# Two residual blocks with spatial gating, convolution, attention, output projection and normalisation

A Trainium2 kernel in raw Bass, and a series of changes to it. Each change is traced through the code, then its result is given.

The kernel gives each engine a `Queue`, and `Queue.do` makes that engine wait on the semaphore tokens it is handed before it issues the instruction, which bumps a semaphore if `do` is given one. Most rotating SBUF buffers come from `Ring` objects: `take` returns a slot with the release tokens recorded for it, and empties that list. In the attention phase `step` pipelines 16 × 8 (row tile, head) units through `scores`, `exps`, `turn1`, `rest1` and `gather`; `finish` then normalises and gates one row tile into `Y`. The next phase transposes `yab` and `Y`, multiplies by the split output weights, adds the scaled residual and applies a layer norm, and the second block is built from similar stages. `phase_end` makes all queues wait for every semaphore count that has grown since the last phase.

## The inputs

The reference program's inputs, by name, type and shape:

~~~text
x: float32 [1, 2048, 1024]
ln_in_g: float32 [1024]
ln_in_b: float32 [1024]
w_in: float32 [1, 1024, 2816]
gmlp_ln_g: float32 [1, 256]
gmlp_ln_b: float32 [1, 256]
w_spatial: float32 [1, 4, 128, 128]
b_spatial: float32 [1, 4, 128]
conv_w: float32 [1, 31, 256]
conv_b: float32 [1, 256]
conv_ln_g: float32 [1, 256]
conv_ln_b: float32 [1, 256]
attn_sink: float32 [1, 8]
rel_bias: float32 [32, 8]
w_out: float32 [1, 1024, 1024]
post_ln_g: float32 [1, 1024]
post_ln_b: float32 [1, 1024]
norm_pre_g_2: float32 [1024]
w_in_2: float32 [1024, 4096]
conv_w_2: float32 [3, 256]
w_out_2: float32 [1024, 1024]
norm_post_g_2: float32 [1024]
~~~

## The kernel

This version passes the check below. Parts that the changes do not touch are left out, as marked.

~~~python
import concourse.bass as bass
from concourse import mybir
F32 = mybir.dt.float32
FR = mybir.dt.float32r
FH = mybir.dt.float16
BF = mybir.dt.bfloat16
ALU = mybir.AluOpType
ACT = mybir.ActivationFunctionType
S, D = 2048, 1024
NT = S // 128
NEG = -1e30
LN_EPS = 1e-5
RMS_EPS = 1e-6
DEEPNORM = 2 ** 0.25
PATTERNS = (1, 4, 16)
PSCALE = 1024.0
class Sem:
    def __init__(self, nc, ctx, name):
        self.h = ctx.enter_context(nc.semaphore(name))
        self.n = 0
    def bump(self, k):
        self.n += k
        return (self, self.n)
# ... lines 24 to 31 left out
class Queue:
    def __init__(self, eng):
        self.eng = eng
        self.seen = {}
    def wait(self, *after):
        for sem, n in flat(after):
            if self.seen.get(sem, 0) < n:
                self.seen[sem] = n
                self.eng.wait_ge(sem.h, n)
    def do(self, fn, *after, sem=None, by=1):
        self.wait(*after)
        ins = fn(self.eng)
        if sem is None:
            return None
        ins.then_inc(sem.h, by)
        return sem.bump(by)
class Ring:
    def __init__(self, bufs, sems=None):
        self.bufs, self.sems = bufs, sems
        self.free = [[] for _ in bufs]
        self.i = -1
    def take(self):
        self.i = (self.i + 1) % len(self.bufs)
        free, self.free[self.i] = self.free[self.i], []
        return self.i, self.bufs[self.i], free
def two_block_program(nc, A, out, ctx, stack):
# ... lines 58 to 60 left out
    def sem(name):
        s = Sem(nc, ctx, name)
        sems.append(s)
        return s
    def scratch(name, shape, dt=F32):
        return nc.dram_tensor("scr_" + name, shape, dt, kind="Internal").ap()
    def f(ap):
        return ap.bitcast(F32)
# ... lines 69 to 74 left out
    def slots(name, n):
        if name not in slot_sems:
            slot_sems[name] = [sem(f"dma_{name}{i}") for i in range(n)]
        return slot_sems[name]
    marked = {}
    def phase_end():
        new = [(s, s.n) for s in sems if s.n > marked.get(s, 0)]
        for s, n in new:
            marked[s] = n
        for q in queues:
            q.wait(new)
    def sb(name, shape, dt=F32, scope=ctx):
        return scope.enter_context(nc.sbuf_tensor(name, shape, dt))
    banks = [ctx.enter_context(nc.psum_tensor(f"bank{i}", [128, 512], F32)) for i in range(8)]
    bank_free = [[] for _ in range(8)]
    class Banks:
        def __init__(self, ids):
            self.ids, self.i = ids, -1
        def take(self):
            self.i = (self.i + 1) % len(self.ids)
            b = self.ids[self.i]
            free, bank_free[b] = bank_free[b], []
            return b, banks[b], free
    def copy_hi(q):
        return (lambda e, o, i: e.activation(o, i, ACT.Copy)) if q is act else (lambda e, o, i: e.tensor_copy(o, i))
# ... lines 100 to 111 left out
    def load_constants(group, pairs):
        for dst, src in pairs:
            sp.do(lambda e: e.dma_start(dst, src, allow_slow_non_contiguous=True), sem=group, by=16)
        return (group, group.n)
    def first_constants():
        return load_constants(m_first, [(ident[:], A["c_ident"]), (gT[:], A["ln_in_g"].rearrange("(t p) -> p t", p=128)),
                                        (bT[:], A["ln_in_b"].rearrange("(t p) -> p t", p=128))])
# ... lines 119 to 128 left out
    def rsqrt(dst, var, eps, after):
        n = dst.shape[-1]
        t = dve.do(lambda e: e.tensor_scalar(dst, var, eps, None, ALU.add), after, sem=d_st)
        return pool.do(lambda e: e.tensor_tensor(dst, dst, power[:, 0:n], ALU.pow), t, t_power, sem=g_pw)
    class Norm:
        def __init__(self, tag, scope, src, gain, bias, t_gain, hi, lo, keep):
            self.t_gain = t_gain
            self.src, self.gain, self.bias, self.hi, self.lo, self.keep = src, gain, bias, hi, lo, keep
# ... lines 137 to 141 left out
            self.applied = None
        def fetch(self, g):
            tiles = []
            for t in range(4):
                i, x, free = self.xs.take()
                r = (4 * g + t) * 128
                tiles.append((i, x, sp.do(lambda e: e.dma_start(x[:], self.src[r:r + 128, :]), free, sem=self.xs.sems[i], by=16)))
            self.fetched = tiles
# ... lines 150 to 176 left out
        def turn(self, g, bk):
            hi, lo, cols = self.hi, self.lo, slice(512 * g, 512 * g + 512)
            for k in range(8):
                b, bank, bfree = bk.take()
                pe.wait(self.applied, bfree, t_first)
                for t in range(4):
                    t_tr = pe.do(lambda e: e.transpose(bank[:, 128 * t:128 * t + 128], self.tiles[t][1][:, 128 * k:128 * k + 128], ident[:]),
                                 sem=p_tr if t == 3 else None)
                j, xb, ffree = self.xf.take()
                kw = dict(bias=self.bias[:, k:k + 1]) if self.bias is not None else {}
                t_f = act.do(lambda e: e.activation(xb[:], bank[:], ACT.Identity, scale=self.gain[:, k:k + 1], **kw), t_tr, ffree, self.t_gain, sem=a_ev)
                bank_free[b] = [t_f]
                t_hi = act.do(lambda e: e.activation(hi[:, k, cols], xb[:], ACT.Copy), t_f, sem=a_hi)
                t_lo = dve.do(lambda e: e.tensor_tensor(lo[:, k, cols], xb[:], f(hi[:, k, cols]), ALU.subtract), t_hi, sem=d_lo)
                self.xf.free[j] = [t_lo]
            for i, x in self.tiles:
                self.xs.free[i] = [t_tr]
            return t_lo
    class Weights:
        def __init__(self, tag, scope, w, n=2, width=256):
            self.w = w.rearrange("(t p) n -> p t n", p=128)
            self.raw = Ring([sb(f"{tag}r{i}", [128, 8, width], scope=scope) for i in range(n)], slots("w", 2))
            self.hi = Ring([sb(f"{tag}h{i}", [128, 8, width], FR, scope=scope) for i in range(2)])
            self.lo = [sb(f"{tag}l{i}", [128, 8, width], FR, scope=scope) for i in range(2)]
        def load(self, cols, fast=False):
            i, raw, free = self.raw.take()
            at = 0
# ... lines 204 to 223 left out
    class Dense:
        def __init__(self, weights, xh, xl, bk):
            self.w, self.xh, self.xl, self.bk, self.loaded = weights, xh, xl, bk, []
        def load(self, chunk, fast=False):
            self.loaded.append((chunk, self.w.load(chunk[0], fast)))
        def group(self, chunk, w, g, ready=None):
            (cols, kind, evacuate), (j, wh, wl, t_w) = chunk, w
            xh, xl = self.xh, self.xl
            pe.wait(t_w, ready)
            steps = {"f": ("f0", "f1"), "n": ("n0", "n1"), "fv": ("f0", "v")}[kind]
            for step in steps:
                b, bank, bfree = self.bk.take()
                pe.wait(bfree)
                if step[0] == "f":
                    u = int(step[1])
# ... lines 239 to 282 left out
    def flat_list(x):
        return list(flat(x if isinstance(x, list) else [x]))
    class Stage:
        def __init__(self, tag, scope, n=3, t=2, halves=True):
            self.f = Ring([sb(f"{tag}s{i}", [128, 512], scope=scope) for i in range(n)], slots("sf", 4))
            halves = 2 if halves else 0
            self.h = Ring([sb(f"{tag}sh{i}", [128, 512], FR, scope=scope) for i in range(halves)], slots("sh", 2))
            self.l = Ring([sb(f"{tag}sl{i}", [128, 512], FR, scope=scope) for i in range(halves)], slots("sl", 2))
            self.t = Ring([sb(f"{tag}st{i}", [128, 512], scope=scope) for i in range(t)])
        def store(self, ring, i, buf, dst, src, after):
            t = sp.do(lambda e: e.dma_start(dst, src), after, sem=ring.sems[i], by=16)
            ring.free[i] = [t]
        def natural(self, dst, c, i):
            return dst[256 * i:256 * i + 256, c:c + 256].rearrange("(u p) c -> p u c", p=128)
# ... lines 297 to 304 left out
        def silu2(self, dst_of):
# ... lines 306 to 314 left out
            return evacuate
        def split(self, src, scale, t, hi_dst, lo_dst, shape=None):
            k, hb, hfree = self.h.take()
            l, lb, lfree = self.l.take()
# ... lines 319 to 326 left out
        def __init__(self, tag, scope, tiles, heads, ones=False):
            self.nt, self.nh, self.ones = tiles, heads, ones
            self.o = Ring([sb(f"{tag}vo{i}", [128, tiles, heads, 194 if ones else 192], BF, scope=scope) for i in range(2)], slots("vo", 2))
            self.t_one = [pool.do(lambda e: e.memset(o[:, :, :, 64:66], 1.0), sem=g_el) for o in self.o.bufs] if ones else None
            self.r = Ring([sb(f"{tag}vr{i}", [128, 512], scope=scope) for i in range(2)])
# ... lines 332 to 334 left out
            def part(m):
                at = 64 * m + (2 if self.ones and m else 0)
                return o[:, :, :, at:at + 64]
            def view(x):
                return x.rearrange("p (t h d) -> p t h d", t=self.nt, h=self.nh)
# ... lines 340 to 359 left out
    AU, AV, AG, BA, BB, BG, CQ, CK, CV, CG = 0, 256, 512, 768, 1024, 1280, 1536, 2048, 2176, 2304
    with stack() as sc:
# ... lines 362 to 368 left out
        def some_late(n):
            for _ in range(min(n, len(late))):
                late.pop(0)()
# ... lines 372 to 374 left out
            def q_evac(p0):
                def evacuate(bank, i, t):
                    r = 128 * (p0 + i // 4)
                    c = 512 * (i % 4)
                    return stg.split(bank[:], -0.125, t, qh[r:r + 128, c:c + 512], ql[r:r + 128, c:c + 512])
                return evacuate
# ... lines 381 to 397 left out
        with stack() as s2:
# ... lines 399 to 401 left out
            def nat(dst, c):
                return lambda i: (stg.natural(dst, c, i), True)
# ... lines 404 to 467 left out
                def both(bank, i, t):
                    r = evacuate(bank, i, t)
                    some_late(2)
                    next(bias_on, None)
                    return r
                return both
            def ug_chunk(c):
                def evacuate(bank, i, t):
# ... lines 476 to 482 left out
                    t1 = act.do(lambda e: e.activation(uu, view[:, :, 0:128], ACT.Gelu_apprx_tanh), sem=a_ev)
                    t2 = dve.do(lambda e: e.scalar_tensor_tensor(th, th, 1.0, view[:, :, 128:256], ALU.add, ALU.mult), t1, sem=d_ev)
                    t3 = dve.do(lambda e: e.scalar_tensor_tensor(o, th, 0.5, uu, ALU.mult, ALU.mult), t2, free, sem=d_ev)
                    stg.t.free[k] = [t3]
                    stg.store(stg.f, j, buf, ug[256 * i:256 * i + 256, 128 * c:128 * c + 128].rearrange("(u p) c -> p u c", p=128), o, t3)
                    return t2
                return evacuate
            conv0[2] = conv_chunk(0)
            av = [[(AV, 256)], "n", None]
            chunks = [conv0,
                      ([(CG, 256)], "n", with_late(stg.silu2(nat(scg, 0)))), ([(BG, 256)], "n", with_late(stg.silu2(nat(sbg, 0)))),
                      ([(BA + 128, 128), (BB + 128, 128)], "f", conv_chunk(1)),
                      ([(AU, 128), (AG, 128)], "n", with_late(ug_chunk(0))), ([(AU + 128, 128), (AG + 128, 128)], "n", with_late(ug_chunk(1)))]
            mm.run(chunks, av)
            some_late(99)
            phase_end()
        with stack() as s2:
            stg = Stage("s5", s2, n=2, halves=False)
            ld = slots("ld", 8)
            vbuf = Ring([sb(f"mv{i}", [128, 2, 256], scope=s2) for i in range(3)])
            cbuf = Ring([sb("mc", [128, 2, 256], scope=s2)])
            vh, vl = sb("mvh", [128, 2, 256], FR, scope=s2), sb("mvl", [128, 2, 256], FR, scope=s2)
            sgate = Ring([sb("mu", [128, 2, 256], scope=s2)], slots("mu", 1))
            cgate = Ring([sb(f"mg{i}", [128, 2, 256], scope=s2) for i in range(2)], slots("mg", 2))
            ycol = Ring([sb(f"my{i}", [128, 2, 256], scope=s2) for i in range(1)], slots("my", 1))
            small = Ring([[sb(f"m{n}{i}", [128, 2, w], scope=s2) for n, w in (("st", 6), ("mv", 2), ("rs", 1))] for i in range(4)])
            ws = sb("ws", [128, 4, 128], scope=s2)
            wsh, wsl = sb("wsh", [128, 4, 128], FR, scope=s2), sb("wsl", [128, 4, 128], FR, scope=s2)
            rows_ = {n: sb("row" + n, [128, 256], scope=s2) for n in ("ag", "ab", "cg", "cb")}
            t_ws = sp.do(lambda e: e.dma_start(ws[:], A["w_spatial"][0].rearrange("h i j -> i h j")), sem=ld[0], by=16)
            for n, a in (("ag", "gmlp_ln_g"), ("ab", "gmlp_ln_b"), ("cg", "conv_ln_g"), ("cb", "conv_ln_b")):
                t_rows = sp.do(lambda e: e.dma_start(rows_[n][:], A[a][0].partition_broadcast(128)), sem=ld[1], by=16)
            tasks, spatial_free, spatial_w = [], [], []
            def tasks_on():
# ... lines 517 to 521 left out
            def with_tasks(evacuate, start=None):
# ... lines 523 to 528 left out
                return both
            def moments(src, after):
                k, (st, mv, rs), free = small.take()
                for u in range(2):
                    t = dve.do(lambda e: e.bn_stats(st[:, u, :], src[:, u, :]), after, free, sem=d_st)
                for u in range(2):
                    t = dve.do(lambda e: e.bn_aggr(mv[:, u, :], st[:, u, :]), t, sem=d_st)
                return k, mv, rs, rsqrt(rs[:, :, 0], mv[:, :, 1], LN_EPS, t)
            def normalise(dst, src, m, after):
                k, mv, rs, t_r = m
                for u in range(2):
                    t = dve.do(lambda e: e.tensor_scalar(dst[:, u, :], src[:, u, :], mv[:, u, 0:1], rs[:, u, :], ALU.subtract, ALU.mult),
                               t_r, after, sem=d_ev)
                small.free[k] = [t]
                return t
            def affine(v, gain, shift, after):
                wide = [128, 2, 256]
                t = pool.do(lambda e: e.tensor_tensor(v[:], v[:], rows_[gain][:].unsqueeze(1).to_broadcast(wide), ALU.mult), after, t_rows, sem=g_el)
                return pool.do(lambda e: e.tensor_tensor(v[:], v[:], rows_[shift][:].unsqueeze(1).to_broadcast(wide), ALU.add), t, sem=g_el)
            def spatial_weights():
                yield
                b, bank, bfree = mm.bk.take()
                pe.wait(bfree, t_ws)
                for h in range(4):
                    t = pe.do(lambda e: e.transpose(bank[:, 128 * h:128 * h + 128], ws[:, h, :], ident[:]), sem=p_tr if h == 3 else None)
# ... lines 554 to 556 left out
                bank_free[b] = [t2]
                spatial_w.append(t2)
            def spatial(i, k, v, t_v):
                rows = slice(256 * i, 256 * i + 256)
                m = moments(v, t_v)
                yield
                t = normalise(v, v, m, None)
                t = affine(v, "ag", "ab", t)
                yield
                n, g, gfree = sgate.take()
                t_g = sp.do(lambda e: e.dma_start(g[:], ug[rows, :].rearrange("(u p) c -> p u c", p=128)), gfree, sem=sgate.sems[n], by=16)
                t_h = act.do(lambda e: e.activation(vh[:], v[:], ACT.Copy), t, spatial_free, sem=a_hi)
                t_l = dve.do(lambda e: e.tensor_tensor(vl[:], v[:], f(vh[:]), ALU.subtract), t_h, spatial_free, sem=d_lo)
                vbuf.free[k] = [t_l]
                yield
                b, bank, bfree = mm.bk.take()
                pe.wait(bfree, t_l, spatial_w)
                for h in range(4):
                    hs = slice(64 * h, 64 * h + 64)
                    t = products(bank[:, 128 * h:128 * h + 128], lambda _: (wsh[:, h, :], wsl[:, h, :]), lambda _: (vh[:, :, hs], vl[:, :, hs]), 1, p_mm)
                spatial_free[:] = [t]
                for h in range(4):
                    hs = slice(64 * h, 64 * h + 64)
                    t2 = dve.do(lambda e: e.scalar_tensor_tensor(
                        g[:, :, hs], bank[:, 128 * h:128 * h + 128].rearrange("p (u d) -> p u d", u=2), bs[:, h:h + 1], g[:, :, hs], ALU.add, ALU.mult),
                        t, t_g, sem=d_ev)
                bank_free[b] = [t2]
                sgate.free[n] = [sp.do(lambda e: e.dma_start(yab[rows, 0:256].rearrange("(u p) c -> p u c", p=128), g[:]), t2, sem=sgate.sems[n], by=16)]
            def conv_branch(i):
                j, y, yfree = ycol.take()
                rows = slice(256 * i, 256 * i + 256)
                t_y = sp.do(lambda e: e.dma_start(y[:], ycv[:, rows].rearrange("(c p) s -> p c s", p=128)), yfree, sem=ycol.sems[j], by=16)
                n, g, gfree = cgate.take()
                t_g = sp.do(lambda e: e.dma_start(g[:], sbg[rows, :].rearrange("(u p) c -> p u c", p=128)), gfree, sem=cgate.sems[n], by=16)
                yield
                b, bank, bfree = mm.bk.take()
                pe.wait(bfree, t_y)
                for q in range(4):
                    u, c = q // 2, q % 2
                    t = pe.do(lambda e: e.transpose(bank[:, 128 * q:128 * q + 128], y[:, c, 128 * u:128 * u + 128], ident[:]), sem=p_tr if q == 3 else None)
                ycol.free[j] = [t]
                view = bank[:].rearrange("p (u c) -> p u c", u=2)
                m = moments(view, t)
                k, v, vfree = cbuf.take()
                t = normalise(v, view, m, vfree)
                bank_free[b] = [t]
                t = affine(v, "cg", "cb", t)
                yield
                l, tb, tfree = stg.t.take()
                th = tb[:].rearrange("p (u c) -> p u c", u=2)
                t = act.do(lambda e: e.activation(th, v[:], ACT.Tanh, scale=0.5), t, tfree, sem=a_ev)
                t1 = dve.do(lambda e: e.scalar_tensor_tensor(v[:], th, 1.0, v[:], ALU.add, ALU.mult), t, sem=d_ev)
                stg.t.free[l] = [t1]
                t1 = dve.do(lambda e: e.scalar_tensor_tensor(g[:], v[:], 0.25, g[:], ALU.mult, ALU.mult), t1, t_g, sem=d_ev)
                cbuf.free[k] = [t1]
                cgate.free[n] = [sp.do(lambda e: e.dma_start(yab[rows, 256:512].rearrange("(u p) c -> p u c", p=128), g[:]), t1, sem=cgate.sems[n], by=16)]
            def av_evac(bank, i, t):
                k, v, free = vbuf.take()
                t1 = act.do(lambda e: e.activation(v[:].rearrange("p u c -> p (u c)"), bank[:], ACT.Gelu_apprx_tanh), t, free, sem=a_ev)
                tasks.append(spatial(i, k, v, t1))
                return t1
            def nat5(dst, c):
                return lambda i: (stg.natural(dst, c, i), True)
            av[2] = with_tasks(av_evac, lambda i: conv_branch(i - 4) if i >= 4 else None)
            tasks.append(spatial_weights())
# ... lines 622 to 625 left out
    with stack() as s1:
        Y = sb("Y", [128, NT, 512], scope=s1)
# ... lines 628 to 636 left out
            def load_next(self, ok):
                if ok:
                    for _ in range(self.bufs):
                        self.load()
# ... lines 641 to 656 left out
        with stack() as sc:
# ... lines 658 to 668 left out
            wo = OutWeights("wo", sc, A["w_out"][0], 128, 1)
            def load_queries(g):
                i, buf, free = qring.take()
                cols = slice(512 * g, 512 * g + 512)
                for hh in range(2):
                    for r in range(2):
                        src = (qh, ql)[hh ^ r][:, cols].rearrange("(j h p) s -> h p j s", h=2, p=64)[hh]
                        t_q = sp.do(lambda e: e.dma_start(f(buf[hh][64 * r:64 * r + 64, :, :]), src), free, sem=qring.sems[i], by=16)
                return (i, buf, t_q)
# ... lines 678 to 690 left out
            wo_split = wo.split(wo_hi, wo_lo, pool, g_w, pool, g_w)
            t_ns = dve.do(lambda e: e.tensor_scalar(nsink[:], sink[:], -1.0, None, ALU.mult), sem=d_nm)
            sbk, tbk, obk = Banks([0, 1, 2, 3]), Banks([4, 5]), Banks([6, 7])
            def scores(n, h, qs):
                lo_t, hi_t = max(n - 1, 0), min(n + 2, NT)
                w = 128 * (hi_t - lo_t)
                off = 128 * (lo_t - n + 1)
                hh, j = h // 4, h % 4
                q, pp = qs["buf"][hh], slice(64 * hh, 64 * hh + 64)
                b, bank, bfree = sbk.take()
                pe.wait(qs["t"], t_k[0:(hi_t + 3) // 4], bfree)
                qc, kc = slice(128 * (n % 4), 128 * (n % 4) + 128), slice(128 * lo_t, 128 * lo_t + w)
                pe.do(lambda e: e.matmul(bank[:, 0:w], q[:, j, qc], kT[hh][:, kc], start=True, stop=False))
                t = pe.do(lambda e: e.matmul(bank[:, 0:w], q[pp, j, qc], kT[2][pp, kc], start=False, stop=True), sem=p_s)
                qs["last"] = t
                m_ = qs["mx"]
                i, sm, free = smr.take()
                t2 = dve.do(lambda e: e.tensor_tensor_reduce(
                    sm[:, 0:w], bank[:, 0:w], bias[:, h, off:off + w], 1.0, nsink[:, h:h + 1], ALU.add, ALU.min, m_[:, 0, h:h + 1]),
                    t, t_ns, t_bias[h], free, qs["mxfree"], sem=d_mx)
                bank_free[b] = [t2]
                return {"n": n, "h": h, "t0": lo_t, "nk": hi_t - lo_t, "w": w, "qs": qs, "sm": (i, sm), "t_sm": t2}
            def exps(u):
                w, h, qs, (i, sm) = u["w"], u["h"], u["qs"], u["sm"]
                m_ = qs["mx"]
                k, pb, pfree = pr.take()
                t = act.do(lambda e: e.activation(
                    pb[:, 0:w], sm[:, 0:w], ACT.Exp, bias=m_[:, 0, h:h + 1], scale=-1.0, accum_out=m_[:, 2, h:h + 1]),
                    u["t_sm"], pfree, qs["mxfree"], sem=a_ex)
                smr.free[i] = [t]
                u["p"], u["t_p"] = (k, pb), t
                if h == 7:
                    qs["t_ex"] = t
                    t1 = dve.do(lambda e: e.tensor_tensor(m_[:, 3, :], sink[:], m_[:, 0, :], ALU.add), u["t_sm"], sem=d_nm)
                    qs["t_sink"] = act.do(lambda e: e.activation(m_[:, 4, :], m_[:, 3, :], ACT.Exp), t1, sem=a_ev)
            def turn1(u):
                w, (k, pb) = u["w"], u["p"]
                b, bank, bfree = tbk.take()
                pe.wait(bfree, u["t_p"])
                for c in range(u["nk"]):
                    t = pe.do(lambda e: e.transpose(bank[:, 128 * c:128 * c + 128], pb[:, 128 * c:128 * c + 128], ident[:]),
                              sem=p_pt if c == u["nk"] - 1 else None)
                pr.free[k] = [t]
                i, ph, pfree = pth.take()
                u["t_h"] = act.do(lambda e: e.activation(ph[:, 0:w], bank[:, 0:w], ACT.Copy, scale=PSCALE), t, pfree, sem=a_pt)
                u["ph"], u["tb"] = (i, ph), (b, bank)
            def rest1(u):
                w, (i, ph), (b, bank) = u["w"], u["ph"], u["tb"]
                pl = ptl[i]
                u["t_l"] = dve.do(lambda e: e.scalar_tensor_tensor(pl[:, 0:w], bank[:, 0:w], PSCALE, ph[:, 0:w], ALU.mult, ALU.subtract),
                                  u["t_h"], sem=d_pt)
                bank_free[b] = [u["t_l"]]
            def gather(u):
                h, qs, (i, ph) = u["h"], u["qs"], u["ph"]
                pl = ptl[i]
                if h == 0:
                    qs["obank"] = obk.take()
                dst = qs["obank"][1][:, 64 * h:64 * h + 64]
                pe.wait(u["t_h"], u["t_l"], t_v[0:(u["t0"] + u["nk"] + 3) // 4], qs["obank"][2])
                for c in range(u["nk"]):
                    pc = slice(128 * c, 128 * c + 128)
                    for m, (a, part) in enumerate(((ph, 0), (ph, 1), (ph, 2), (pl, 0), (pl, 1))):
                        v0 = 192 * (h // 4) + 64 * part
                        last = c == u["nk"] - 1 and m == 4
                        t = pe.do(lambda e: e.matmul(dst, a[:, pc], vt[:, u["t0"] + c, v0:v0 + 64], start=(c == 0 and m == 0), stop=last),
                                  sem=p_o if last else None)
                pth.free[i] = [t]
                if h == 7:
                    finish(u["n"], t, qs)
            def finish(n, t, qs):
                m_, b, bank = qs["mx"], *qs["obank"][:2]
                t3 = dve.do(lambda e: e.tensor_tensor(m_[:, 2, :], m_[:, 2, :], m_[:, 4, :], ALU.add), qs["t_sink"], qs["t_ex"], sem=d_nm)
                t4 = dve.do(lambda e: e.reciprocal(m_[:, 3, :], m_[:, 2, :]), t3, sem=d_nm)
                t4 = dve.do(lambda e: e.tensor_scalar(m_[:, 3, :], m_[:, 3, :], 0.5 / PSCALE, None, ALU.mult), t4, sem=d_nm)
                yv = Y[:, n, :].rearrange("p (h d) -> p h d", h=8)
                t5 = dve.do(lambda e: e.tensor_tensor(yv, bank[:].rearrange("p (h d) -> p h d", h=8),
                                                      m_[:, 3, :].unsqueeze(2).to_broadcast([128, 8, 64]), ALU.mult), t4, t, sem=d_ev)
                bank_free[b] = [t5]
                mx.free[qs["mxi"]] = [t5]
                i, g, gfree = qs["gate"]
                t6 = pool.do(lambda e: e.tensor_tensor(Y[:, n, :], Y[:, n, :], g[:], ALU.mult), t5, qs["t_gate"], sem=g_el)
                gring.free[i] = [t6]
            flight = []
            def step(new):
                flight.insert(0, scores(*new) if new else None)
                old = flight[4] if len(flight) > 4 else None
                if old:
                    turn1(old)
                if len(flight) > 1 and flight[1]:
                    exps(flight[1])
                if old:
                    rest1(old)
                if len(flight) > 6:
                    done = flight.pop()
                    if done:
                        gather(done)
            for n in range(NT):
                if n % 4 == 0:
                    qbuf = next_q
                if n % 4 == 1 and n < 13:
                    next_q = load_queries(n // 4 + 1)
                mi, m_, mfree = mx.take()
                gi = gring.take()
                t_gate = sp.do(lambda e, n=n, g=gi[1]: e.dma_start(g[:], scg[128 * n:128 * n + 128, :]), gi[2], sem=gring.sems[gi[0]], by=16)
                qs = {"buf": qbuf[1], "t": qbuf[2], "mx": m_, "mxi": mi, "mxfree": mfree, "gate": gi, "t_gate": t_gate}
                for h in range(8):
                    step((n, h, qs))
                next(wo_split, None)
                if n % 4 == 3:
                    qring.free[qbuf[0]] = [qs["last"]]
            for _ in range(6):
                step(None)
            phase_end()
        with stack() as sc:
            yin = Ring([sb(f"yin{i}", [128, 512], scope=sc) for i in range(3)], slots("yin", 3))
            yt = Ring([[sb(f"yt{n}{i}", [128, 8, 128], FR, scope=sc) for n in "hl"] for i in range(3)])
            bc = {n: sb("bc" + n, [128, D], scope=sc) for n in ("g", "b", "pg", "pb")}
            xr = Ring([sb(f"xr{i}", [128, D], scope=sc) for i in range(5)], slots("xr", 5))
            xo = slots("xo", 5)
            st = sb("stP", [128, 5, 12], scope=sc)
            mv = sb("mvP", [128, 5, 2], scope=sc)
            rs = sb("rsP", [128, 5], scope=sc)
            tbk, mbk = Banks([0, 1, 2, 3]), Banks([4, 5, 6, 7])
            def fetch(s_):
                i, yb, free = yin.take()
                t_y = sp.do(lambda e: e.dma_start(yb[:], yab[128 * s_:128 * s_ + 128, :]), free, sem=yin.sems[i], by=16)
                k, xb, xfree = xr.take()
                t_x = sp.do(lambda e: e.dma_start(xb[:], x[128 * s_:128 * s_ + 128, :]), xfree, sem=xr.sems[k], by=16)
                return {"s": s_, "y": (i, yb, t_y), "x": (k, xb), "t_x": t_x}
            def residual(u):
                s_, (k, xb) = u["s"], u["x"]
                t = dve.do(lambda e: e.tensor_scalar(xb[:], xb[:], mu_in[:, s_:s_ + 1], rs_in[:, s_:s_ + 1], ALU.subtract, ALU.mult), u["t_x"], sem=d_ev)
                t = pool.do(lambda e: e.tensor_tensor(xb[:], xb[:], bc["g"][:], ALU.mult), t, t_g, sem=g_el)
                u["t_x"] = pool.do(lambda e: e.tensor_tensor(xb[:], xb[:], bc["b"][:], ALU.add), t, sem=g_el)
            def turn(u):
                i, yb, t_y = u["y"]
                j, (yh, yl), free = yt.take()
                for half in range(2):
                    b, bank, bfree = tbk.take()
                    pe.wait(bfree, t_y)
                    for c in range(4):
                        src = yb[:, 128 * c:128 * c + 128] if half == 0 else Y[:, u["s"], 128 * c:128 * c + 128]
                        t = pe.do(lambda e: e.transpose(bank[:, 128 * c:128 * c + 128], src, ident[:]), sem=p_tr if c == 3 else None)
                    ks = slice(4 * half, 4 * half + 4)
                    flat_bank = bank[:].rearrange("p (k s) -> p k s", k=4)
                    t1 = act.do(lambda e: e.activation(yh[:, ks, :], flat_bank, ACT.Copy), t, free, sem=a_hi)
                    t2 = dve.do(lambda e: e.tensor_tensor(yl[:, ks, :], flat_bank, f(yh[:, ks, :]), ALU.subtract), t1, free, sem=d_lo)
                    bank_free[b] = [t2]
                    if half == 0:
                        yin.free[i] = [t]
                u["yt"], u["t_yt"] = (j, yh, yl), t2
            def project(u):
                (j, yh, yl), (k, xb) = u["yt"], u["x"]
                pe.wait(u["t_yt"])
                for h in range(2):
                    b, bank, bfree = mbk.take()
                    pe.wait(bfree, wo.done[h])
                    cs = slice(512 * h, 512 * h + 512)
                    t = products(bank[:], lambda c: (yh[:, c, :], yl[:, c, :]), lambda c: (wo.hi[:, c, cs], wo.lo[:, c, cs]), 8, p_mm)
                    t_z = dve.do(lambda e: e.tensor_tensor(xb[:, cs], bank[:], xb[:, cs], ALU.add), t, u["t_x"], sem=d_ev)
                    bank_free[b] = [t_z]
                    t_s = dve.do(lambda e: e.bn_stats(st[:, k, 6 * h:6 * h + 6], xb[:, cs]), t_z, sem=d_st)
                yt.free[j] = [t]
                t_a = dve.do(lambda e: e.bn_aggr(mv[:, k, :], st[:, k, :]), t_s, sem=d_st)
                u["t_r"] = rsqrt(rs[:, k:k + 1], mv[:, k, 1:2], LN_EPS, t_a)
            def finish1(u):
                s_, (k, xb) = u["s"], u["x"]
                t = dve.do(lambda e: e.tensor_scalar(xb[:], xb[:], mv[:, k, 0:1], rs[:, k:k + 1], ALU.subtract, ALU.mult), u["t_r"], sem=d_ev)
                t = pool.do(lambda e: e.tensor_tensor(xb[:], xb[:], bc["pg"][:], ALU.mult), t, sem=g_el)
                t = pool.do(lambda e: e.tensor_tensor(xb[:], xb[:], bc["pb"][:], ALU.add), t, sem=g_el)
                xr.free[k] = [sp.do(lambda e: e.dma_start(x1[128 * s_:128 * s_ + 128, :], xb[:]), t, sem=xo[k], by=16)]
            row = [fetch(0)]
            for n, a in (("g", A["ln_in_g"]), ("b", A["ln_in_b"]), ("pg", A["post_ln_g"]), ("pb", A["post_ln_b"])):
                t_bc = sp.do(lambda e: e.dma_start(bc[n][:], a.partition_broadcast(128)), sem=ld[0], by=16)
            t_g = pool.do(lambda e: e.tensor_scalar(bc["g"][:], bc["g"][:], DEEPNORM, None, ALU.mult), t_bc, sem=g_el)
            t_g = pool.do(lambda e: e.tensor_scalar(bc["b"][:], bc["b"][:], DEEPNORM, None, ALU.mult), t_bc, sem=g_el)
            row += [fetch(1), fetch(2)]
            residual(row[0])
            residual(row[1])
            turn(row[0])
            for n in range(NT):
                if n + 1 < NT:
                    turn(row[n + 1])
                if n > 0:
                    finish1(row[n - 1])
                if n + 2 < NT:
                    residual(row[n + 2])
                project(row[n])
                if n + 3 < NT:
                    row.append(fetch(n + 3))
            finish1(row[-1])
            phase_end()
    w2 = A["w_in_2"]
# ... lines 884 to 886 left out
    VW = 194
# ... lines 888 to 899 left out
            def v_evac(c):
                def evacuate(bank, i, t):
                    return val.split(bank, t, v23[256 * i:256 * i + 256, 4 * VW * c:4 * VW * c + 4 * VW].rearrange("(u p) c -> p u c", p=128))
                return evacuate
# ... lines 904 to 954 left out
            def nat(dst, c):
                return lambda i: (stg.natural(dst, c, i), True)
# ... lines 957 to 1003 left out
    PW = 132
# ... lines 1005 to 1011 left out
    def combine(j, quarter, ki, own, t_own, final, delay, q_, q_sem, q_dma):
# ... lines 1013 to 1026 left out
        M, E = ce[:, 3], [ce[:, n] for n in range(3)]
# ... lines 1028 to 1047 left out
        N = [h[:, :, :, 0:64] for h in heads]
# ... lines 1049 to 1058 left out
        y2_done[j, quarter] = gt.free[k]
    def combine_on(most=4):
        for task in combining[:most]:
            try:
                next(task)
            except StopIteration:
                combining.remove(task)
    with stack() as sc:
# ... lines 1067 to 1105 left out
        def load_values(j, d):
            i, buf, free = vr.take()
            for gs, view in rows_of(v23, d, 2 * VW * j, 2 * VW):
                t = sp.do(lambda e: e.dma_start(buf[:, gs, :], view), free, sem=vr.sems[i], by=16)
            return (i, buf, t)
        def scores2(un):
# ... lines 1112 to 1120 left out
            bnk, bank, bfree = sbk.take()
            pe.wait(t_q, bfree, t_zero)
            for hh in range(2):
                dst = bank[:, 256 * hh:256 * hh + w]
# ... lines 1125 to 1151 left out
        def turn2(u):
            nk, w = u["nk"], u["w"]
            k, pb = u["p"]
            b, bank, bfree = tbk.take()
            pe.wait(bfree, u["t_p"])
            for hh in range(2):
                for c in range(nk):
# ... lines 1159 to 1164 left out
        def rest2(u):
            w, (i, ph), (b, bank) = u["w"], u["ph"], u["tb"]
            pl = ptl[i]
            u["t_l"] = dve.do(lambda e: e.scalar_tensor_tensor(pl[:, 0:2 * w], bank[:, 0:2 * w], PSCALE, ph[:, 0:2 * w], ALU.mult, ALU.subtract),
                              u["t_h"], sem=d_pt)
            bank_free[b] = [u["t_l"]]
        def gather2(u):
# ... lines 1172 to 1178 left out
            bnk, bank, bfree = o["obank"]
            pe.wait(u["t_h"], u["t_l"], t_v, bfree)
            for hh in range(2):
                c0 = 130 * (g % 2) + 65 * hh
# ... lines 1183 to 1216 left out
        def step2(new):
            flight.insert(0, scores2(new) if new else None)
            old = flight[4] if len(flight) > 4 else None
            if old:
                turn2(old)
            if len(flight) > 1 and flight[1]:
                exps2(flight[1])
            if old:
                rest2(old)
            if len(flight) > 6:
                done = flight.pop()
                if done:
                    gather2(done)
        units = [(j, d) for j in range(6) for d in (PATTERNS if j < 5 else PATTERNS[::-1])]
        t_mask = sp.do(lambda e: e.dma_start(mask2[:], A["c_mask2"]), sem=ld[0], by=16)
        loading = load_pair(0, 4)
        for _ in range(10):
            pair = next(loading)
        val, next_pair = load_values(0, 1), None
        for _ in loading:
            pass
        for n, (j, d) in enumerate(units):
            o = {"ob": []}
            nxt = None
            for g in range(16):
                step2((j, d, g, pair, val, o))
                combine_on(2 if (j, d) == (5, 1) else 4)
                if g == 6 and n + 1 < len(units):
                    nxt = load_values(*units[n + 1])
                if g == 7 and d == 1:
                    loading = load_pair(j + 1) if j + 1 < 6 else iter(())
                wp.load_next((j, d, g) == (5, 4, 0))
                if (g + 16 * PATTERNS.index(d) if d < 16 else 0) >= 8 and g % 2 == 0:
                    next_pair = next(loading, None) or next_pair
            val = nxt
            if d == 16 and j + 1 < 6:
                assert next(loading, None) is None
                pair = next_pair
        for _ in range(6):
            step2(None)
            combine_on(2)
        phase_end()
    with stack() as sc:
        wp_hi, wp_lo = (sb("wp" + n, [128, 8, D], FR, scope=sc) for n in "hl")
        combine_on(2)
        wp_split = wp.split(wp_hi, wp_lo, act, a_hi, dve, d_lo)
        for _ in range(2):
            next(wp_split)
        yn = Ring([sb(f"yn{i}", [128, 768], scope=sc) for i in range(3)], slots("yn", 3))
        yt2 = Ring([[sb(f"y2t{n}{i}", [128, 8, 128], FR, scope=sc) for n in "hl"] for i in range(3)], slots("y2", 3))
        pg = sb("pg2", [128, D], scope=sc)
        xr = Ring([sb(f"x2r{i}", [128, D], scope=sc) for i in range(3)], slots("xr", 5))
        yo_ = Ring([sb(f"yo{i}", [128, D], scope=sc) for i in range(3)], slots("out", 3))
        sq = sb("sq", [128, 512], scope=sc)
        ss_ = sb("ss", [128, 3, 4], scope=sc)
        t_pg = sp.do(lambda e: e.dma_start(pg[:], A["norm_post_g_2"].partition_broadcast(128)), sem=ld[0], by=16)
        tbk, mbk = Banks([0, 1, 2, 3]), Banks([4, 5, 6, 7])
        def fetch2(s_):
# ... lines 1275 to 1285 left out
        def turn_out(u):
            (i, yb, t_y), (j, yh, yl) = u["y"], u["yt"]
            for k0, n in ((0, 4), (4, 2)):
                b, bank, bfree = tbk.take()
                pe.wait(bfree, t_y)
                for c in range(n):
                    t = pe.do(lambda e: e.transpose(bank[:, 128 * c:128 * c + 128], yb[:, 128 * (k0 + c):128 * (k0 + c) + 128], ident[:]),
# ... lines 1293 to 1300 left out
        def project2(u):
            j, yh, yl = u["yt"]
            o_, ybuf, ofree = yo_.take()
            pe.wait(u["t_yt"])
            bks = []
            for h in range(2):
                b, bank, bfree = mbk.take()
                pe.wait(bfree, wp.done[h])
                cs_ = slice(512 * h, 512 * h + 512)
                t = products(bank[:], lambda c: (yh[:, c, :], yl[:, c, :]), lambda c: (wp.hi[:, c, cs_], wp.lo[:, c, cs_]), 8, p_mm)
# ... lines 1311 to 1345 left out
_INS = ["x", "ln_in_g", "ln_in_b", "w_in", "gmlp_ln_g", "gmlp_ln_b", "w_spatial", "b_spatial", "conv_w", "conv_b",
        "conv_ln_g", "conv_ln_b", "attn_sink", "rel_bias", "w_out", "post_ln_g", "post_ln_b", "norm_pre_g_2",
        "w_in_2", "conv_w_2", "w_out_2", "norm_post_g_2"]
def _constants():
# ... lines 1350 to 1369 left out
    c["c_cos"] = np.ascontiguousarray(np.tile(np.cos(ang).T, (4, 1)).astype(f32))
    c["c_sin"] = np.ascontiguousarray(np.tile(np.sin(ang).T, (4, 1)).astype(f32))
    return c
def kernel(**inputs):
# ... lines 1374 to 1381 left out
    for name, a in {**given, **_constants()}.items():
        arrays[f"in_{name}"] = a
        args[name] = nc.dram_tensor(f"in_{name}", a.shape, _mybir.dt.from_np(a.dtype), kind="ExternalInput").ap()
    out = nc.dram_tensor("out_0", (1, S, D), F32, kind="ExternalOutput").ap()
# ... lines 1386 to 1390 left out
~~~

## The check

Each version is built for the chip and then run in the instruction-level simulator with its race detector on. The run must end, and the outputs must be finite and agree with the reference within bounds. A version can fail by a data race (a PSUM bank conflict among them), a semaphore race, a deadlock, NaN or inf, wrong values, a read of memory that it has not written, or a refusal by the build. The simulator fills memory that was never written with NaN and refuses most reads of bytes that still belong to an earlier tile.

## Change 1, to the kernel above

~~~diff
--- before.py
+++ after.py
@@ -784,6 +784,15 @@
                     done = flight.pop()
                     if done:
                         gather(done)
+            def load_queries(g):
+                i, buf, free = qring.take()
+                cols = slice(512 * g, 512 * g + 512)
+                for hh in range(2):
+                    for r in range(2):
+                        src = (qh, ql)[hh ^ r][:, cols].rearrange("(j h p) s -> h p j s", h=2, p=64)[hh]
+                        t_q = sp.do(lambda e: e.dma_start(f(buf[hh][64 * r:64 * r + 64, :, :]), src), free, sem=qring.sems[i], by=16)
+                return (i, buf, t_q)
+            next_q = load_queries(0)
             for n in range(NT):
                 if n % 4 == 0:
                     qbuf = next_q
@@ -798,7 +807,7 @@
                 next(wo_split, None)
                 if n % 4 == 3:
                     qring.free[qbuf[0]] = [qs["last"]]
-            for _ in range(6):
+            for _ in range(5):
                 step(None)
             phase_end()
         with stack() as sc:
@@ -810,6 +819,10 @@
             st = sb("stP", [128, 5, 12], scope=sc)
             mv = sb("mvP", [128, 5, 2], scope=sc)
             rs = sb("rsP", [128, 5], scope=sc)
+            for n, a in (("g", A["ln_in_g"]), ("b", A["ln_in_b"]), ("pg", A["post_ln_g"]), ("pb", A["post_ln_b"])):
+                t_bc = sp.do(lambda e: e.dma_start(bc[n][:], a.partition_broadcast(128)), sem=ld[0], by=16)
+            t_g = pool.do(lambda e: e.tensor_scalar(bc["g"][:], bc["g"][:], DEEPNORM, None, ALU.mult), t_bc, sem=g_el)
+            t_g = pool.do(lambda e: e.tensor_scalar(bc["b"][:], bc["b"][:], DEEPNORM, None, ALU.mult), t_bc, sem=g_el)
             tbk, mbk = Banks([0, 1, 2, 3]), Banks([4, 5, 6, 7])
             def fetch(s_):
                 i, yb, free = yin.take()
@@ -859,12 +872,7 @@
                 t = pool.do(lambda e: e.tensor_tensor(xb[:], xb[:], bc["pg"][:], ALU.mult), t, sem=g_el)
                 t = pool.do(lambda e: e.tensor_tensor(xb[:], xb[:], bc["pb"][:], ALU.add), t, sem=g_el)
                 xr.free[k] = [sp.do(lambda e: e.dma_start(x1[128 * s_:128 * s_ + 128, :], xb[:]), t, sem=xo[k], by=16)]
-            row = [fetch(0)]
-            for n, a in (("g", A["ln_in_g"]), ("b", A["ln_in_b"]), ("pg", A["post_ln_g"]), ("pb", A["post_ln_b"])):
-                t_bc = sp.do(lambda e: e.dma_start(bc[n][:], a.partition_broadcast(128)), sem=ld[0], by=16)
-            t_g = pool.do(lambda e: e.tensor_scalar(bc["g"][:], bc["g"][:], DEEPNORM, None, ALU.mult), t_bc, sem=g_el)
-            t_g = pool.do(lambda e: e.tensor_scalar(bc["b"][:], bc["b"][:], DEEPNORM, None, ALU.mult), t_bc, sem=g_el)
-            row += [fetch(1), fetch(2)]
+            row = [fetch(n) for n in range(3)]
             residual(row[0])
             residual(row[1])
             turn(row[0])
~~~

The change defines `load_queries` again just before the `NT` loop and calls `load_queries(0)` there, runs five empty `step(None)` calls in place of six, and issues the `bc` loads before the first `fetch`. Two things are to be checked: whether the empty steps carry the last unit through `gather` and `finish`, and whether every `qring` load waits for earlier accesses to its slot.

`step` inserts one entry at the front of `flight` and pops when `len(flight) > 6`, so a unit entered at step s reaches `gather` at step s + 6. The loop makes 16 × 8 = 128 steps: the last unit enters at step 127 and needs step 133, but five `step(None)` calls end at 132. `finish` for n = 15 is skipped, and `turn(row[15])` transposes a `Y[:, 15, :]` it never filled.

That fault lies one phase later; another comes at n = 1. `qbuf = next_q` runs at n = 0, before the loop assigns `next_q`, so the kernel already held a `qring` slot. The added `load_queries(0)` takes the next slot and replaces `next_q`. The first slot is then neither waited on through `qs["t"]` nor released by `qring.free[qbuf[0]]`.

Loading group 1 during group 0 needs at least two slots. With two, `load_queries(1)` takes the abandoned slot with an empty `free`, and SP overwrites it without waiting. The Trainium skill's DMA page says one queue does not order two DMAs; only the completion semaphore does.

Verdict: it fails with a data race.

Result: the version failed with a data race.

~~~text
RaceCondition: Single-core race (core 0)
WRITE(qTA0) without proper synchronization with prior op WRITE(qTA0) that updates dma_q0 to 16, but this WRITE only waited on dma_q0 >= 0. Both are SDMA packets (numbered per (queue, engine) ring, over the whole run, in the order their producers registered them): prior is packets on HWDGE queue of SP (qSPDynamicHW) engines 0,1,2,3,4,5,6,7,8,9,10,11,12,13,14,15 (#202 on engine 0); current is packets on HWDGE queue of SP (qSPDynamicHW) engines 0,1,2,3,4,5,6,7,8,9,10,11,12,13,14,15 (#238 on engine 0): same ring (engine 0), but no packet from #202 up to (not including) #238 carries DMB or WB, and  [cut]
[cut]
~~~

## Change 2, to the kernel above

~~~diff
--- before.py
+++ after.py
@@ -707,7 +707,7 @@
                 i, sm, free = smr.take()
                 t2 = dve.do(lambda e: e.tensor_tensor_reduce(
                     sm[:, 0:w], bank[:, 0:w], bias[:, h, off:off + w], 1.0, nsink[:, h:h + 1], ALU.add, ALU.min, m_[:, 0, h:h + 1]),
-                    t, t_ns, t_bias[h], free, qs["mxfree"], sem=d_mx)
+                    t, t_ns, t_bias, free, qs["mxfree"], sem=d_mx)
                 bank_free[b] = [t2]
                 return {"n": n, "h": h, "t0": lo_t, "nk": hi_t - lo_t, "w": w, "qs": qs, "sm": (i, sm), "t_sm": t2}
             def exps(u):
@@ -746,7 +746,7 @@
                 if h == 0:
                     qs["obank"] = obk.take()
                 dst = qs["obank"][1][:, 64 * h:64 * h + 64]
-                pe.wait(u["t_h"], u["t_l"], t_v[0:(u["t0"] + u["nk"] + 3) // 4], qs["obank"][2])
+                pe.wait(u["t_h"], u["t_l"], t_v, qs["obank"][2])
                 for c in range(u["nk"]):
                     pc = slice(128 * c, 128 * c + 128)
                     for m, (a, part) in enumerate(((ph, 0), (ph, 1), (ph, 2), (pl, 0), (pl, 1))):
@@ -761,26 +761,26 @@
                 m_, b, bank = qs["mx"], *qs["obank"][:2]
                 t3 = dve.do(lambda e: e.tensor_tensor(m_[:, 2, :], m_[:, 2, :], m_[:, 4, :], ALU.add), qs["t_sink"], qs["t_ex"], sem=d_nm)
                 t4 = dve.do(lambda e: e.reciprocal(m_[:, 3, :], m_[:, 2, :]), t3, sem=d_nm)
-                t4 = dve.do(lambda e: e.tensor_scalar(m_[:, 3, :], m_[:, 3, :], 0.5 / PSCALE, None, ALU.mult), t4, sem=d_nm)
                 yv = Y[:, n, :].rearrange("p (h d) -> p h d", h=8)
                 t5 = dve.do(lambda e: e.tensor_tensor(yv, bank[:].rearrange("p (h d) -> p h d", h=8),
                                                       m_[:, 3, :].unsqueeze(2).to_broadcast([128, 8, 64]), ALU.mult), t4, t, sem=d_ev)
                 bank_free[b] = [t5]
                 mx.free[qs["mxi"]] = [t5]
                 i, g, gfree = qs["gate"]
-                t6 = pool.do(lambda e: e.tensor_tensor(Y[:, n, :], Y[:, n, :], g[:], ALU.mult), t5, qs["t_gate"], sem=g_el)
+                t6 = dve.do(lambda e: e.scalar_tensor_tensor(Y[:, n, :], Y[:, n, :], 0.5 / PSCALE, g[:], ALU.mult, ALU.mult),
+                            t5, qs["t_gate"], sem=d_ev)
                 gring.free[i] = [t6]
             flight = []
             def step(new):
                 flight.insert(0, scores(*new) if new else None)
-                old = flight[4] if len(flight) > 4 else None
+                old = flight[3] if len(flight) > 3 else None
                 if old:
                     turn1(old)
-                if len(flight) > 1 and flight[1]:
-                    exps(flight[1])
+                if flight[0]:
+                    exps(flight[0])
                 if old:
                     rest1(old)
-                if len(flight) > 6:
+                if len(flight) > 5:
                     done = flight.pop()
                     if done:
                         gather(done)
~~~

The change waits on all of `t_bias` and `t_v`, moves the gating multiply and the `0.5 / PSCALE` factor into one vector instruction, and shortens `flight`, with `exps` in the same step as `scores`. Two things are to be checked: whether `smr`, `pr` and `pth` slots are released before reuse under the new `flight` positions, and whether `Y` is scaled exactly once and ordered by `t5` and `t6`.

Unit u takes `smr` in `scores` at step u, and `exps(flight[0])` records its release in that same step. It takes `pr` at step u; `turn1` releases it at step u + 3, ahead of that step's `exps`, so three units hold slots. The version it starts from takes at u + 1 and releases at u + 4: also three. `pth` is held from u + 3 to `gather` at u + 5, against u + 4 to u + 6: three in both. The last unit enters at step 127 and leaves at 132, within the six empty steps. Waiting on all of `t_bias` and `t_v` includes the tokens needed, all issued earlier.

`m_[:, 3, :]` now holds the bare reciprocal, since the `tensor_scalar` is gone; `t6` multiplies by `0.5 / PSCALE` once. `t6` waits on `t5` and `qs["t_gate"]`. The Trainium skill's VectorE page names a semaphore among the cures for such a same-engine read after write, and `t5` supplies it. `gring.free[i]` carries `t6`, and `phase_end` orders `d_ev` before `turn` reads `Y`.

Verdict: it passes the check.

Result: the version passed the check.

## Change 3, to the kernel above

~~~diff
--- before.py
+++ after.py
@@ -768,7 +768,8 @@
                 bank_free[b] = [t5]
                 mx.free[qs["mxi"]] = [t5]
                 i, g, gfree = qs["gate"]
-                t6 = pool.do(lambda e: e.tensor_tensor(Y[:, n, :], Y[:, n, :], g[:], ALU.mult), t5, qs["t_gate"], sem=g_el)
+                t6 = dve.do(lambda e: e.scalar_tensor_tensor(Y[:, n, :], Y[:, n, :], 0.5 / PSCALE, g[:], ALU.mult, ALU.mult),
+                            t5, qs["t_gate"], sem=d_ev)
                 gring.free[i] = [t6]
             flight = []
             def step(new):
@@ -810,6 +811,10 @@
             st = sb("stP", [128, 5, 12], scope=sc)
             mv = sb("mvP", [128, 5, 2], scope=sc)
             rs = sb("rsP", [128, 5], scope=sc)
+            for n, a in (("g", A["ln_in_g"]), ("b", A["ln_in_b"]), ("pg", A["post_ln_g"]), ("pb", A["post_ln_b"])):
+                t_bc = sp.do(lambda e: e.dma_start(bc[n][:], a.partition_broadcast(128)), sem=ld[0], by=16)
+            t_g = pool.do(lambda e: e.tensor_scalar(bc["g"][:], bc["g"][:], DEEPNORM, None, ALU.mult), t_bc, sem=g_el)
+            t_g = pool.do(lambda e: e.tensor_scalar(bc["b"][:], bc["b"][:], DEEPNORM, None, ALU.mult), t_bc, sem=g_el)
             tbk, mbk = Banks([0, 1, 2, 3]), Banks([4, 5, 6, 7])
             def fetch(s_):
                 i, yb, free = yin.take()
@@ -859,12 +864,7 @@
                 t = pool.do(lambda e: e.tensor_tensor(xb[:], xb[:], bc["pg"][:], ALU.mult), t, sem=g_el)
                 t = pool.do(lambda e: e.tensor_tensor(xb[:], xb[:], bc["pb"][:], ALU.add), t, sem=g_el)
                 xr.free[k] = [sp.do(lambda e: e.dma_start(x1[128 * s_:128 * s_ + 128, :], xb[:]), t, sem=xo[k], by=16)]
-            row = [fetch(0)]
-            for n, a in (("g", A["ln_in_g"]), ("b", A["ln_in_b"]), ("pg", A["post_ln_g"]), ("pb", A["post_ln_b"])):
-                t_bc = sp.do(lambda e: e.dma_start(bc[n][:], a.partition_broadcast(128)), sem=ld[0], by=16)
-            t_g = pool.do(lambda e: e.tensor_scalar(bc["g"][:], bc["g"][:], DEEPNORM, None, ALU.mult), t_bc, sem=g_el)
-            t_g = pool.do(lambda e: e.tensor_scalar(bc["b"][:], bc["b"][:], DEEPNORM, None, ALU.mult), t_bc, sem=g_el)
-            row += [fetch(1), fetch(2)]
+            row = [fetch(n) for n in range(3)]
             residual(row[0])
             residual(row[1])
             turn(row[0])
~~~

The change moves the gating multiply in `finish` from `pool` to a `dve` `scalar_tensor_tensor` with the scalar `0.5 / PSCALE`, and issues the `bc` loads and their scaling before the first `fetch`. Two things are to be checked: whether the factor `0.5 / PSCALE` reaches `Y` exactly once through `m_[:, 3, :]` and `t6`, and whether `t_bc` and `t_g` cover every later read of `bc`.

In `finish`, `t4` is first the `reciprocal` of `m_[:, 2, :]` into `m_[:, 3, :]`. The next line, which the diff keeps, multiplies `m_[:, 3, :]` by `0.5 / PSCALE`. `t5` multiplies the bank by that column into `Y[:, n, :]`, so `Y` already holds the factor. The new `t6` computes `Y * (0.5 / PSCALE) * g`. With `PSCALE = 1024.0` the factor is 1/2048, and it now enters twice: all of `Y`, 16 row tiles of 512 columns, comes out 2048 times too small.

The `bc` loads bump `ld[0]` four times by 16, and both scaling instructions on `pool` wait for the last count through `t_bc`. `residual` waits on `t_g`, whose count includes both scalings, and `finish1` reads `bc["pg"]` and `bc["pb"]` on `pool`, after that queue has waited. The move is therefore ordered.

`turn` feeds `Y` as the second half of the projection's input, next to the unshrunk `yab` half, and `project` adds the product to the residual. The layer norm rescales that sum as a whole, so the attention share stays almost absent and the output is wrong.

Verdict: it gives wrong values.

Result: the version gave wrong values.

~~~text
output 0 (1, 2048, 1024): relative error 5.077e-02 (under 2e-2 is asked for); farthest at (0, 1398, 97): -37.4420166015625 for -62.32691192626953
~~~
